# A change to a kernel

A Trainium2 kernel in Tile. Each change is traced through the code before it is run; then its result is given, and at the end why.

## The inputs

From the reference program:

~~~python
D_MODEL = 1024
BATCH = 1
SEQ = 1024
DEPTH = 1
CHUNK = 64
D_MIX = D_MODEL
HEAD_DIM = 64
SGU_WIDTH = D_MIX // 4
SGU_HEADS = SGU_WIDTH // HEAD_DIM
SGU_BLOCK = 128
S5_WIDTH = D_MIX // 4
S5_GROUP = 16
S5_N_GROUPS = S5_WIDTH // S5_GROUP
S5_STATE = 64
S5_DT_MIN = 0.001
S5_DT_MAX = 0.1
ATTN_WIDTH = D_MIX // 2
ATTN_HEADS = ATTN_WIDTH // HEAD_DIM
BAND_CHUNKS = 9
BAND = BAND_CHUNKS * CHUNK
MAX_REL = 256
IN_COLS = 2 * SGU_WIDTH + S5_WIDTH + 3 * ATTN_WIDTH
OUT_NORM_GROUP = 64
N_EXPERT_GROUPS = 4
EXPERTS_PER_GROUP = 4
N_EXPERTS = N_EXPERT_GROUPS * EXPERTS_PER_GROUP
TOP_K = 2
D_EXPERT = D_MODEL // 4
EPS = 1e-6
NEG_INF = -1e30
kernel_name = "hybrid_chunk_causal_parallel_heads_hmoe"
~~~

The reference program's inputs, by name, type and shape:

~~~text
x: float32 [1, 1024, 1024]
norm_mix: float32 [1, 1024]
w_in: float32 [1, 1024, 2304]
sgu_norm: float32 [1, 256]
sgu_w: float32 [1, 4, 128, 128]
sgu_b: float32 [1, 4, 128]
s5_lambda_re: float32 [1, 16, 64]
s5_lambda_im: float32 [1, 16, 64]
s5_log_dt: float32 [1, 16]
s5_b_re: float32 [1, 16, 64, 16]
s5_b_im: float32 [1, 16, 64, 16]
s5_c_re: float32 [1, 16, 16, 64]
s5_c_im: float32 [1, 16, 16, 64]
s5_d: float32 [1, 256]
s5_glu_w: float32 [1, 256, 256]
s5_glu_b: float32 [1, 256]
q_norm: float32 [1, 64]
k_norm: float32 [1, 64]
rel_bias: float32 [1, 8, 513]
out_norm: float32 [1, 1024]
w_out: float32 [1, 1024, 1024]
norm_ffn: float32 [1, 1024]
router_group_w: float32 [1, 1024, 4]
router_group_b: float32 [1, 4]
router_expert_w: float32 [1, 4, 1024, 4]
router_expert_b: float32 [1, 4, 4]
w_gate: float32 [1, 16, 1024, 256]
w_up: float32 [1, 16, 1024, 256]
w_down: float32 [1, 16, 256, 1024]
~~~

## The kernel

This version passes the check below. Parts that the changes do not touch are left out, as marked.

~~~python
import concourse.bass as bass
import concourse.tile as tile
from concourse import mybir
F32 = mybir.dt.float32
F32R = mybir.dt.float32r
BF = mybir.dt.bfloat16
I32 = mybir.dt.int32
AF = mybir.ActivationFunctionType
OP = mybir.AluOpType
AX = mybir.AxisListType
PSUM = bass.MemoryType.PSUM
DRAM = bass.MemoryType.DRAM
S = 1024
D = 1024
KD = 8
NT = 8
NH = 8
NG = 16
NE = 16
EPS = 1e-6
BIG = 1e30
MAGIC_I = 1597463007.0
RND = 12582912.0
SLOTS = 16
FARS = 9
FAR = {"xt", "s5c", "bc_in", "bcm", "s5d", "z5_0", "z5_1", "wsr", "wsh", "vn", "vh", "vl", "oa", "sqa", "w1t", "w1",
       "cs", "cst", "zz", "f5", "w2", "tp5", "yT", "sg5", "sq5", "gluw", "oc", "x2", "h2", "hg", "y", "rwd", "nrel", "zer", "vt"}
def trunk(tc, A, dbg=None, upto="all"):
# ... lines 29 to 31 left out
    def enter(cm):
        stack.append(cm)
        return cm.__enter__()
    consts = enter(tc.tile_pool(name="consts", bufs=1))
    slots = enter(tc.tile_pool(name="slots", bufs=1))
    raws = enter(tc.tile_pool(name="raws", bufs=4))
    small = enter(tc.tile_pool(name="small", bufs=4))
    work = enter(tc.tile_pool(name="work", bufs=2))
    dram = enter(tc.tile_pool(name="dram", bufs=1, space=DRAM))
    region = [None]
    def phase(name):
        if region[0]:
            region[0].__exit__(None, None, None)
            stack.remove(region[0])
        region[0] = tc.tile_pool(name=name, bufs=1, reuse_waits="tile")
        pl = enter(region[0])
        def get(nm, shape, dt=F32, tag="a", bufs=16):
            return pl.tile(shape, dt, name=nm, tag=tag, bufs=bufs)
        return get
    local = phase("proj")
    psum_cm = tc.tile_pool(name="psum", bufs=1, space=PSUM)
    psum = enter(psum_cm)
    def const(name, shape, dt=F32):
        return consts.tile(shape, dt, name=name)
    def slot(name, shape, dt=F32, far=None):
        far = name in FAR if far is None else far
        return slots.tile(shape, dt, name=name, tag="far" if far else "slot", bufs=FARS if far else SLOTS)
    def raw(name, shape, dt=F32):
        return raws.tile(shape, dt, name=name, tag="raw")
    def big(name, shape, dt=F32):
        return psum.tile(shape, dt, name=name, tag="big", bufs=3)
    def acc(name, shape, dt=F32):
        return psum.tile(shape, dt, name=name, tag="acc", bufs=2)
    def bc(ap, shape):
        return ap.to_broadcast(shape)
    def dump(name, view):
        if dbg is not None and name in dbg:
            sp.dma_start(dbg[name], view)
    side = []
    def tick(n=1):
        while n and side:
            try:
                next(side[0])
                n -= 1
            except StopIteration:
                side.pop(0)
    def f32(ap):
        return ap.bitcast(F32)
    def rsqrt_steps(out, ss, n, mean):
        p = out.shape[0]
        h = small.tile([128, 16], F32, name="rq_h", tag="rq_h")
        a = small.tile([128, 16], F32, name="rq_a", tag="rq_a")
        y = small.tile([128, 16], F32, name="rq_y", tag="rq_y")
# ... lines 85 to 96 left out
    def rsqrt(*args):
        for _ in rsqrt_steps(*args):
            pass
    def split(hi, lo, src, eng_lo=None):
        act.activation(hi, src, AF.Copy)
        (eng_lo or dve).tensor_tensor(lo, src, f32(hi), op=OP.subtract)
    def mm3(out, ah, al, bh, bl, first, last):
        pe.matmul(out, ah, bh, start=first, stop=False)
        pe.matmul(out, ah, bl, start=False, stop=False)
        pe.matmul(out, al, bh, start=False, stop=last)
    x = A["x"].rearrange("b s d -> (b s) d")
    xt = {}
    def load_x(tb):
        t = slot("xt", [128, D])
        sp.dma_start(t, x[tb * 128:(tb + 1) * 128, :])
        return t
# ... lines 113 to 116 left out
    def junk():
        return work.tile([128, D], BF, name="junk", tag="w2")
    def bcast_row(name, src, n):
        t = slot(name, [128, n])
        act.dma_start(t, bass.AP(tensor=src.tensor, offset=src.offset, ap=[[0, 128], [1, n]]))
        return t
# ... lines 123 to 141 left out
    def proj(out, sel, w):
        his, los = w
        for k in range(KD):
            mm3(out, hT[k][:, sel], lT[k][:, sel], his[k], los[k], k == 0, k == KD - 1)
    gz = []
    rs = const("rs", [128, NT])
    def sgu_proj(tb):
        a = acc("pj", [128, 512])
        proj(a, slice(tb * 128, (tb + 1) * 128), W["sgu"])
        if tb % 2 == 0:
            gz.append(slot("gz", [128, 2, 512]))
        act.activation(gz[tb // 2][:, tb % 2], a, AF.Gelu_apprx_tanh, scale=rs[:, tb:tb + 1])
    W = {}
    xs = {0: load_x(0), 1: load_x(1)}
    for pr in range(4):
# ... lines 157 to 172 left out
        ss = small.tile([128, 2], F32, name="ssx")
# ... lines 174 to 180 left out
    rd = dram.tile([NT, 128], F32, name="rd")
# ... lines 182 to 199 left out
    def sgu():
        for tq in range(2):
            gq_ = gz[2 * tq:2 * tq + 2]
            sv = small.tile([128, 4], F32, name="sv")
            rv = small.tile([128, 4], F32, name="rv")
# ... lines 205 to 233 left out
            so = small.tile([128, 16], F32, name="so")
            ro = small.tile([128, 16], F32, name="ro")
# ... lines 236 to 241 left out
    def tmp(shape, p=128):
        n = 1
        for q in shape[1:]:
            n *= q
        o = carve["o"]
        carve["o"] = o + n
        assert o + n <= 1024
        v = carve["t"][0:p, o:o + n]
        if len(shape) == 3:
            v = v.rearrange("p (a b) -> p a b", a=shape[1])
        if len(shape) == 4:
            v = v.rearrange("p (a b c) -> p a b c", a=shape[1], b=shape[2])
        return v
# ... lines 255 to 289 left out
    SC = 6.283185
    def angles(eng, cs, mul, g0, ng, n, t1, t2):
        sh = [128, ng, n]
        m = bc(mul[:, None, :], sh)
        eng.tensor_tensor(t1, bc(f32(tH)[:, g0:g0 + ng, None], sh), m, op=OP.mult)
        eng.tensor_scalar(t2, t1, RND, RND, op0=OP.add, op1=OP.subtract)
        eng.tensor_tensor(t1, t1, t2, op=OP.subtract)
        eng.tensor_tensor(t2, bc(tL[:, g0:g0 + ng, None], sh), m, op=OP.mult)
        eng.tensor_tensor(t1, t1, t2, op=OP.add)
        eng.tensor_scalar(t2, t1, RND, RND, op0=OP.add, op1=OP.subtract)
        eng.tensor_tensor(cs[:, 1], t1, t2, op=OP.subtract)
        eng.tensor_scalar(t1, cs[:, 1], 0.25, None, op0=OP.add)
        eng.tensor_scalar(t2, t1, RND, RND, op0=OP.add, op1=OP.subtract)
        eng.tensor_tensor(cs[:, 0], t1, t2, op=OP.subtract)
        act.activation(cs, cs, AF.Sin, scale=SC)
    ak = const("ak", [128, 2, NG, 9])
# ... lines 306 to 347 left out
    bx, by = bc_in[:, 0], bc_in[:, 1]
# ... lines 349 to 363 left out
    lagd = dram.tile([NG, 16, 15 * 16], F32, name="lagd")
# ... lines 365 to 372 left out
    dve.tensor_tensor(dg, bc(d5[:, :, None], [16, NG, 16]), bc(ident[0:16, None, 0:16], [16, NG, 16]), op=OP.mult)
    side.append(sgu())
    z5 = [slot(f"z5_{i}", [128, 8, 8, 16]) for i in range(2)]
    for j in range(8):
        a = acc("pj", [128, 256])
        proj(a, slice(j, S, 8), W["s5"])
        for i in range(2):
            act.activation(z5[i][:, :, 7 - j, :], a[:, i * 128:(i + 1) * 128].rearrange("p (g h) -> p g h", g=8),
                           AF.Copy, scale=r8[:, j:j + 1])
        tick()
    y5 = [slot(f"y5_{i}", [128, 8, 128]) for i in range(2)]
    u5 = [slot(f"u5_{i}", [128, 8, 128]) for i in range(2)]
    def s5():
        for h in range(2):
# ... lines 387 to 389 left out
            act.activation(u5[h], p, AF.Copy)
        yield
        sh = [128, 4, 8, 16]
        t_, w_, tp_, cs_, f_, w2_ = {}, {}, {}, {}, {}, {}
        def powers(b):
            g0 = 4 * b
            t = t_[b] = slot("w1t", [128, 2, 4, 8, 16])
            dve.tensor_tensor(t[:, 0], bc(akr[:, g0:g0 + 4, 0:8, None], sh), bc(P1[:, g0:g0 + 4, None, :], sh), op=OP.mult)
            pool.tensor_tensor(t[:, 1], bc(aki[:, g0:g0 + 4, 0:8, None], sh), bc(P2[:, g0:g0 + 4, None, :], sh), op=OP.mult)
            dve.tensor_tensor(t[:, 0], t[:, 0], t[:, 1], op=OP.add)
        def taps(b):
# ... lines 401 to 414 left out
            tp_[b] = work.tile([128, 4, 128], F32, name="tp5", tag="ohs")
# ... lines 416 to 447 left out
        def outputs(b):
            g0 = 4 * b
            w2 = w2_[b] = slot("w2", [128, 2, 4, 8, 16])
            ar, ai = bc(akr[:, g0:g0 + 4, 1:9, None], sh), bc(aki[:, g0:g0 + 4, 1:9, None], sh)
            p3, p4 = bc(P3[:, g0:g0 + 4, None, :], sh), bc(P4[:, g0:g0 + 4, None, :], sh)
            dve.tensor_tensor(w2[:, 0], ar, p3, op=OP.mult)
            pool.tensor_tensor(w2[:, 1], ai, p4, op=OP.mult)
            dve.tensor_tensor(w2[:, 0], w2[:, 0], w2[:, 1], op=OP.add)
            dve.tensor_copy(w2[0:64, 1], w2[64:128, 0])
            dve.tensor_scalar(w2[64:128, 1], w2[0:64, 0], -1.0, None, op0=OP.mult)
        def result(b):
            g0, w2, f, tp = 4 * b, w2_[b], f_[b], tp_[b]
            py = big("s5y", [128, 4, 8, 16])
            for g in range(4):
                o = py[:, g].rearrange("p i h -> p (i h)")
                for q in range(2):
                    pe.matmul(o, f[:, q, g, :], w2[:, q, g].rearrange("p i h -> p (i h)"), start=(q == 0), stop=False)
                pe.matmul(o, u5[b // 2][:, (g0 + g) % 8, :], tp[:, g, :], start=False, stop=True)
            yo = y5[b // 2][:, :, (b % 2) * 64:(b % 2) * 64 + 64].rearrange("p i (g h) -> p g i h", g=4)
            act.activation(yo, py, AF.Gelu_apprx_tanh)
        powers(0)
        rotation(0)
        yield
        taps(0)
        powers(1)
        yield
        for b in range(4):
            scan(b)
            outputs(b)
            yield
            if b < 3:
                taps(b + 1)
                rotation(b + 1)
            yield
            result(b)
            if b < 2:
                powers(b + 2)
            yield
        act.dma_start(glub, bass.AP(tensor=A["glu_b"].tensor, offset=A["glu_b"].offset, ap=[[0, 128], [1, 256]]))
        gluw = slot("gluw", [128, 2, 256])
        act.dma_start(gluw, A["glu_w"].rearrange("(k p) n -> p k n", p=128))
        for iq in range(2):
# ... lines 490 to 494 left out
            act.activation(yT, p, AF.Copy)
            yield
            a = big("glu", [128, 4, 256])
            for i in range(4):
# ... lines 499 to 503 left out
            for h in range(2):
                pool.tensor_tensor(y5[h][:, 4 * iq:4 * iq + 4, :], y5[h][:, 4 * iq:4 * iq + 4, :],
                                   sg[:, :, h * 128:(h + 1) * 128], op=OP.mult)
            yield
        if dbg is not None and "o_b" in dbg:
            for h in range(2):
                sp.dma_start(dbg["o_b"].rearrange("(c i) n -> c i n", i=8)[:, :, h * 128:(h + 1) * 128], y5[h])
        for h in range(2):
# ... lines 512 to 514 left out
            s5s = small.tile([128, 8, 2], F32, name="s5s")
            r5s = small.tile([128, 8, 2], F32, name="r5s")
            dve.tensor_reduce(s5s, sq, axis=AX.X, op=OP.add)
            rsqrt(r5s.rearrange("p a b -> p (a b)"), s5s.rearrange("p a b -> p (a b)"), 16, 1.0 / 64)
            pool.tensor_tensor(yv, yv, bc(r5s[:, :, :, None], [128, 8, 2, 64]), op=OP.mult)
            yield
    side.append(s5())
    nrel = slot("nrel", [NH, 767])
    act.dma_start(nrel, A["relx"])
    dve.tensor_scalar(nrel, nrel, -1.0, None, op0=OP.mult)
    bd = dram.tile([NH, 128, 767], F32, name="bd")
# ... lines 526 to 528 left out
    def qk_proj(name, w):
        out = []
        for tb in range(NT):
            a = acc("pj", [128, 512])
            proj(a, slice(tb * 128, (tb + 1) * 128), w)
            if tb % 2 == 0:
                out.append(slot(name, [128, 2, 512]))
                s16 = small.tile([128, 2, 8], F32, name="s16")
                r16 = small.tile([128, 2, 8], F32, name="r16")
            act.activation(out[-1][:, tb % 2], a, AF.Copy, scale=rs[:, tb:tb + 1])
            sq = work.tile([128, 512], F32, name="sqk", tag="w2")
            act.activation(sq, a, AF.Square, scale=rs[:, tb:tb + 1])
            dve.tensor_reduce(s16[:, tb % 2], sq.rearrange("p (h c) -> p h c", c=64), axis=AX.X, op=OP.add)
            if tb % 2 == 1:
                rsqrt(r16.rearrange("p a b -> p (a b)"), s16.rearrange("p a b -> p (a b)"), 16, 1.0 / 64)
                ov = out[-1].rearrange("p t (h c) -> p t h c", c=64)
                dve.tensor_tensor(ov, ov, bc(r16[:, :, :, None], [128, 2, 8, 64]), op=OP.mult)
            tick(2 if name == "kt" else 1)
        return out
    kt_ = qk_proj("kt", W["k"])
# ... lines 549 to 556 left out
    def here(name, shape, i):
        return local(name, shape, F32R, tag="x", bufs=6) if i else raws.tile(shape, F32R, name=name, tag="raw")
    def q_T(i):
# ... lines 560 to 564 left out
        for r, rows, other in sides:
            act.activation(q2[rows, r:8:2], pq[rows], AF.Copy, scale=gq[rows])
            if r == 0:
                yield
        for r, rows, other in sides:
            dve.scalar_tensor_tensor(q2[other, r:8:2], pq[rows], gq[rows], f32(q2[rows, r:8:2]),
# ... lines 571 to 590 left out
    for q in range(2):
        t = work.tile([128, 4, 128], F32, name="nb0", tag="ohs")
        sp.dma_start(t, bass.AP(tensor=bv.tensor, offset=bv.offset + q * 4 * 128 * 767 + 639,
                                ap=[[766, 128], [128 * 767, 4], [1, 128]]))
        pool.memset(t[0:64, :, 64:128], BIG)
        nb0.append(t)
    vt = []
    for tb in range(NT):
        if tb in (2, 3, 4):
            for _ in (k_T, q_T, k_T)[tb - 2](int(tb == 4)) or ():
                pass
        a = acc("pj", [128, 512])
        proj(a, slice(tb * 128, (tb + 1) * 128), W["v"])
        if tb % 2 == 0:
            vt.append(slot("vt", [128, 2, 512]))
        act.activation(vt[-1][:, tb % 2], a, AF.Copy, scale=rs[:, tb:tb + 1])
        tick()
    tick(100)
    local = phase("attn")
    nbias = []
    for h in range(NH):
        t = local("nbias", [128, 640], tag="nb", bufs=8)
        sp.dma_start(t, bass.AP(tensor=bv.tensor, offset=bv.offset + h * 128 * 767 + 127, ap=[[766, 128], [1, 640]]))
        pool.memset(t[0:64, 576:640], BIG)
        pool.memset(t[64:128, 0:64], BIG)
        nbias.append(t)
    def scores(i, hs):
        j0 = max(0, i - 4)
# ... lines 619 to 621 left out
        ps = big("ps", [128, 1024])
        st = local("st", [128, 640], tag="st", bufs=4)
        mn = small.tile([128, 4], F32, name="mn")
        at = [off] if len(hs) == 1 else [512 * (h % 2) + n * (q // 2) for q, h in enumerate(hs)]
# ... lines 626 to 638 left out
    def soft(i, hs, ps, st, mn):
        n = (min(i, 4) + 1) * 128
        for q, h in enumerate(hs):
            v = st[:, q * n:q * n + n]
            act.activation(v, v, AF.Exp, scale=-1.0, bias=mn[:, q:q + 1], accum_out=ols[i][:, h:h + 1])
    ols, pos = {}, {}
    def swap(i, hs, ps, st, mn):
        nb = len(hs) * (min(i, 4) + 1)
        pp = ps[:, 0:640].rearrange("p (b q) -> p b q", b=5)
        for b in range(nb):
            pe.transpose(pp[:, b], st[:, b * 128:(b + 1) * 128], ident)
        ph = local("pth", [128, 5, 128], F32R, tag="pth", bufs=2)
        pl = local("ptl", [128, 5, 128], F32R, tag="ptl", bufs=2)
        split(ph[:, :nb], pl[:, :nb], pp[:, :nb])
        return i, hs, ph, pl
    def weighted(i, hs, ph, pl):
# ... lines 655 to 663 left out
        if hs[-1] % 4 == 3:
            oT = work.tile([64, 4, 128], F32, name="ocT", tag="w2")
            act.activation(oT, po, AF.Copy)
            return i, hs[-1] // 4, oT
    def finish(i, hh, oT):
        p2 = acc("po2", [128, 4, 64])
        for q in range(4):
            pe.transpose(p2[:, q], oT[:, q], ident[0:64, 0:64])
        rl = small.tile([128, 4], F32, name="rl")
        dve.reciprocal(rl, ols[i][:, 4 * hh:4 * hh + 4])
        dve.tensor_tensor(oc[i // 2][:, i % 2, hh * 256:hh * 256 + 256].rearrange("p (h c) -> p h c", c=64), p2,
                          bc(rl[:, :, None], [128, 4, 64]), op=OP.mult)
    oTb, woh, wol, rwo, oT = [], [], [], [], {}
    gffn = br = wr = wr2 = None
    def ssm_T(h, q):
        p = acc("oTbp", [128, 4, 128])
        for i in range(4):
            pe.transpose(p[:, i], y5[h][:, 4 * q + i], ident)
        if q == 0:
            oTb.append((slot(f"oTbh{h}", [128, S], F32R), slot(f"oTbl{h}", [128, S], F32R, far=True)))
        oh, ol = (t.rearrange("p (c i) -> p i c", i=8)[:, 4 * q:4 * q + 4] for t in oTb[h])
        split(oh, ol, p)
    def o_norm(p_):
        s16 = small.tile([128, 2, 8], F32, name="s16")
        r16 = small.tile([128, 2, 8], F32, name="r16")
        for t in range(2):
            sq = work.tile([128, 512], F32, name="sqc", tag="w2")
            act.activation(sq, oc[p_][:, t], AF.Square)
            yield
            dve.tensor_reduce(s16[:, t], sq.rearrange("p (h c) -> p h c", c=64), axis=AX.X, op=OP.add)
            yield
        yield from rsqrt_steps(r16.rearrange("p a b -> p (a b)"), s16.rearrange("p a b -> p (a b)"), 16, 1.0 / 64)
        for t in range(2):
            ov = oc[p_][:, t].rearrange("p (h c) -> p h c", c=64)
            pool.tensor_tensor(ov, ov, bc(r16[:, t, :, None], [128, 8, 64]), op=OP.mult)
    def o_T(tb, ks, get, psum_):
        if ks.start == 0:
            oT[tb] = [get(n_, [128, 6, 128], F32R) for n_ in ("oTh", "oTl")]
        p = psum_("oTp", [128, ks.stop - ks.start, 128])
        for k in range(ks.start, ks.stop):
            src = oa[tb // 4][:, tb % 4, k * 128:(k + 1) * 128] if k < 2 else \
                oc[tb // 2][:, tb % 2, (k - 2) * 128:(k - 1) * 128]
            pe.transpose(p[:, k - ks.start], src, ident)
        split(oT[tb][0][:, ks], oT[tb][1][:, ks], p)
    def w_out_load(k):
        rwo.append(raw("rwo", [128, D]))
        sp.dma_start(rwo[k], A["w_out"][k * 128:(k + 1) * 128, :])
    def w_out_split(k, get, eng=None):
        if k >= len(rwo):
            w_out_load(k)
        h = get("woh", [128, D], F32R)
        l = get("wol", [128, D], F32R)
        act.activation(h, rwo[k], AF.Copy, scale=gout[:, k:k + 1])
        (eng or dve).scalar_tensor_tensor(l, rwo[k], gout[:, k:k + 1], f32(h), op0=OP.mult, op1=OP.subtract)
        woh.append(h)
        wol.append(l)
    def out_steps(h):
        nonlocal gffn, br, wr, wr2
# ... lines 722 to 730 left out
        if h == 7:
            gffn = bcast_row("gffn", A["norm_ffn"], D)
            wr = work.tile([128, KD, 20], F32, name="wr", tag="ohs")
# ... lines 734 to 736 left out
    def v_split(p_, ts):
        sh = [128, 2, 512]
        if ts.start == 0:
            vs[p_] = slot("v_h", sh, F32R), local("v_l", sh, F32R, tag="x", bufs=6) if p_ == 3 else \
                slot("v_l", sh, F32R, far=p_ == 2)
        h, l = vs[p_]
        if p_:
            pool.tensor_copy(h, vt[p_])
            pool.tensor_tensor(l, vt[p_], f32(h), op=OP.subtract)
        else:
            split(h[:, ts], l[:, ts], vt[p_][:, ts])
# ... lines 748 to 751 left out
    with tc.manual_schedule(engines=four):
        plan = [(i, tuple(range(h, h + g))) for i in range(NT) for g in ({0: 4, 1: 2}.get(i, 1),) for h in range(0, NH, g)]
        prep, sc, sw, fin, last = None, {}, {}, None, len(plan)
        for n in range(last + 3):
# ... lines 756 to 761 left out
            if n < last:
                if h == 0:
                    ols[i] = small.tile([128, 8], F32, name="ol")
# ... lines 765 to 781 left out
            if i < NT and i % 2 == 0 and h == 0:
                oc.append(slot("oc", [128, 2, 512]))
            if (i, h) in ((0, 4), (1, 2), (2, 5), (2, 6)):
                ssm_T(i // 2, int((i, h) in ((1, 2), (2, 6))))
            if i in (2, 4, 6) and h == 4:
                side.append(o_norm(i // 2 - 1))
            tick(2 if i >= NT - 1 else 1)
            if i == 7:
                out_steps(h)
        finish(*fin)
        tick(100)
    if dbg is not None and "o_c" in dbg:
        for q in range(4):
# ... lines 795 to 797 left out
    h2d = dram.tile([S, D], F32, name="h2d")
    lg = const("lg", [128, NT, 20])
    def room(name, shape, dt=F32):
        return slot(name, shape, dt, far=True)
    wgu, wd = A["w_gu"], A["w_down"]
    class Expert:
        def __init__(self, e):
            self.e = e
            self.g = {}
            self.d = {}
        def fetch_gu(self, i, get, q=sp):
            t = get("rwg", [128, D])
            q.dma_start(t.rearrange("p (k c) -> p k c", k=2),
                        wgu[self.e].rearrange("(p k) c -> p k c", k=8)[:, 2 * i:2 * i + 2, :])
            self.g[i] = [t]
        def fetch_gu4(self, get, q=sp):
            for i in range(4):
                self.fetch_gu(i, get, q)
        def fetch_d2(self, q=sp):
            for r in range(2):
                t = raw("rwd", [128, D])
                q.dma_start(t, wd[self.e, r * 128:(r + 1) * 128, :])
                self.d[r] = [t]
        def hi(self, which, i, get=slot):
            pc = getattr(self, which)[i]
            pc.append(get(which + "h", [128, D], F32R))
            act.activation(pc[1], pc[0], AF.Copy)
        def lo(self, which, i, eng, get=None):
            pc = getattr(self, which)[i]
            t = (get or (local if which == "g" else room))(which + "l", [128, D], F32R)
            eng.tensor_tensor(t, pc[0], f32(pc[1]), op=OP.subtract)
            pc[0] = t
        def gu(self, k, r):
            l, h = self.g[k // 2]
            return [t[:, (k % 2) * 512:(k % 2) * 512 + 512].rearrange("p (m c) -> p m c", m=2)
                    [:, :, r * 128:(r + 1) * 128] for t in (h, l)]
        def dn(self, r, ns):
            l, h = self.d[r]
            return h[:, ns], l[:, ns]
    order = [4 * (i % 4) + i // 4 for i in range(NE)]
    X = [Expert(e) for e in order]
    xrs, x2s, x2p, x2T, r1s, lgp, accs = {}, {}, {}, {}, {}, {}, {}
    def o_load(tb):
        xrs[tb] = slot("xr", [128, D])
        sp.dma_start(xrs[tb], x[tb * 128:(tb + 1) * 128, :])
    def o_mm(tb, nb, ks):
        oh, ol_ = oT[tb]
        tsl = slice(tb * 128, (tb + 1) * 128)
        ns = slice(nb * 512, nb * 512 + 512)
        for k in ks:
            if k == 0:
                accs[nb] = acc("pj", [128, 512])
            if k in (2, 3):
                ah, al = oTb[k - 2][0][:, tsl], oTb[k - 2][1][:, tsl]
            else:
                kk = k if k < 2 else k - 2
                ah, al = oh[:, kk], ol_[:, kk]
            mm3(accs[nb], ah, al, woh[k][:, ns], wol[k][:, ns], k == 0, k == KD - 1)
            if k == KD - 1:
                if nb == 0:
                    x2s[tb] = slot("x2", [128, D], far=False)
                dve.tensor_tensor(x2s[tb][:, ns], accs[nb], xrs[tb][:, ns], op=OP.add)
    def x2_T(tb, q):
        if q == 0:
            x2p[tb] = big("x2p", [128, KD, 128])
            x2T[tb] = [slot(n_, [128, KD, 128], F32R) for n_ in ("x2Th", "x2Tl")]
            r1s[tb] = small.tile([128, 6], F32, name="r1")
        ks = slice(4 * q, 4 * q + 4)
        for k in range(4 * q, 4 * q + 4):
            pe.transpose(x2p[tb][:, k], x2s[tb][:, k * 128:(k + 1) * 128], ident)
        act.activation(junk()[:, 0:512], x2s[tb][:, q * 512:q * 512 + 512], AF.Square, accum_out=r1s[tb][:, q:q + 1])
        split(x2T[tb][0][:, ks], x2T[tb][1][:, ks], x2p[tb][:, ks])
        if q == 0:
            dve.tensor_scalar(r1s[tb][:, 0:1], r1s[tb][:, 0:1], D * EPS, None, op0=OP.add)
    def x2_norm(tb, between=None):
        e0, s1, h, hk, a, y = (r1s[tb][:, i:i + 1] for i in range(6))
        dve.tensor_scalar(h, s1, e0, 1.0 / D, op0=OP.add, op1=OP.mult)
        dve.tensor_scalar(y.bitcast(I32), h.bitcast(I32), -0.5, MAGIC_I, op0=OP.mult, op1=OP.add)
        dve.tensor_scalar(hk, h, -1.0 / 8192, None, op0=OP.mult)
        for hh, c in ((h, -3.0), (h, -12.0), (hk, 0.09375)):
            if c > 0 and between:
                between()
            dve.scalar_tensor_tensor(a, y, hh, y, op0=OP.mult, op1=OP.mult)
            dve.scalar_tensor_tensor(y, a, c, y, op0=OP.add, op1=OP.mult)
        r1s[tb] = y
    def logits(tb):
        a = lgp[tb] = big("lgp", [128, 512])
        for k, low in [(k, 0) for k in range(KD - 1)] + [(k, 1) for k in range(KD)] + [(KD - 1, 0)]:
            n = 20 if low else 40
            pe.matmul(a[0:n, 0:128], wr2[:, k, 0:n], x2T[tb][low][:, k], start=(k == 0 and not low),
                      stop=(k == KD - 1 and not low))
    def logits_T(tb):
        a = lgp[tb]
        ls = small.tile([40, 128], F32, name="ls", bufs=2)
        dve.tensor_copy(ls, a[0:40, 0:128])
        pe.transpose(a[:, 256:296], ls, ident[0:40, 0:40])
    def logits_add(tb):
        a = lgp[tb]
        dve.scalar_tensor_tensor(lg[:, tb], a[:, 256:276], r1s[tb], br, op0=OP.mult, op1=OP.add)
        dve.scalar_tensor_tensor(lg[:, tb], a[:, 276:296], r1s[tb], lg[:, tb], op0=OP.mult, op1=OP.add)
    def x2_out(tb):
        tsl = slice(tb * 128, (tb + 1) * 128)
        sp.dma_start(out[tsl, :], x2s[tb])
        if dbg is not None and "x2" in dbg:
            sp.dma_start(dbg["x2"][tsl, :], x2s[tb])
    h2s = {}
    def h2_in(tb, q):
        if q == 0:
            h2s[tb] = slot("h2", [128, D])
        cs = slice(q * 512, q * 512 + 512)
        pool.tensor_tensor(h2s[tb][:, cs], x2s[tb][:, cs], gffn[:, cs], op=OP.mult)
    def h2_out(tb):
        h2 = h2s[tb]
        for q in range(2):
            cs = slice(q * 512, q * 512 + 512)
            act.activation(h2[:, cs], h2[:, cs], AF.Copy, scale=r1s[tb])
        sp.dma_start(h2d[tb * 128:(tb + 1) * 128, :], h2)
    def rt(name, shape, dt=F32):
        return consts.tile(shape, dt, name=name)
# ... lines 917 to 942 left out
    EARLY = NT - 2
    exs, rkp = {}, []
    def choose(ts):
        T = ts.stop - ts.start
        if ts.start == 0:
            carve["t"] = slot("rtc", [128, 1024])
        carve["o"] = 0
        v = lg[:, ts].rearrange("p t (a c) -> p t a c", c=4)
        sh = [128, T, 5, 4]
        cm = tmp([128, T * 5, 16]).rearrange("p a (i j) -> p a i j", i=4)
        mx = tmp([128, T, 5])
        ex = tmp(sh)
        vf = v.rearrange("p t a c -> p (t a) c")
        sq = [128, T * 5, 4, 4]
        rank = tmp([128, T * 5, 4])
        dve.tensor_tensor(cm, bc(vf[:, :, None, :], sq), bc(vf[:, :, :, None], sq), op=OP.subtract)
        dve.tensor_reduce(mx, v, axis=AX.X, op=OP.max)
        dve.tensor_tensor(cm, cm, bc(thr[:, None], sq), op=OP.is_gt)
        dve.tensor_tensor(ex, v, bc(mx[:, :, :, None], sh), op=OP.subtract)
        dve.tensor_reduce(rank, cm, axis=AX.X, op=OP.add)
        act.activation(ex, ex, AF.Exp)
        rv = rank.rearrange("p (t a) c -> p t a c", a=5)
        ohg = tmp([128, T, 4])
        dve.tensor_scalar(ohg, rv[:, :, 0], 0.0, None, op0=OP.is_equal)
        s4_ = [128, T, 4, 4]
        dve.scalar_tensor_tensor(sel[:, ts].rearrange("p t (g e) -> p t g e", g=4), rv[:, :, 1:5], 2.0,
                                 bc(ohg[:, :, :, None], s4_), op0=OP.is_lt, op1=OP.mult)
        exs[ts.start] = ex
    def places_in(ts):
        if not rkp:
            rkp.append(big("rkp", [128, 2, 512]))
        T = ts.stop - ts.start
        pf = rkp[0][:, 0 if ts.start == 0 else 1, 0:T * NE]
        base = tmp([128, T, NE])
        dve.scalar_tensor_tensor(base, sel[:, ts], -1.0, bc(tix[:, ts, None], [128, T, NE]), op0=OP.add, op1=OP.mult)
        sf = sel[:, ts].rearrange("p t e -> p (t e)")
        if ts.start == 0:
            pe.matmul(pf, tri, sf, start=True, stop=False)
            for s_ in range(1, T):
                pe.matmul(pf[:, s_ * NE:], ones, sf[:, :(T - s_) * NE], start=False, stop=(s_ == T - 1))
        else:
            for t in range(T):
                o = pf[:, t * NE:(t + 1) * NE]
                for s_ in range(ts.start + t):
                    pe.matmul(o, ones, sel[:, s_], start=(s_ == 0), stop=False)
                pe.matmul(o, tri, sel[:, ts.start + t], start=False, stop=True)
        dve.tensor_tensor(rk[:, ts], pf.rearrange("p (t e) -> p t e", e=NE), base, op=OP.add)
    def gates(ts):
        T = ts.stop - ts.start
        ex = exs[ts.start]
        g, m = gat[:, ts], meta[:, ts]
        gs = tmp([128, T, 2])
        dve.tensor_reduce(gs[:, :, 0], ex[:, :, 0], axis=AX.X, op=OP.add)
        dve.tensor_tensor(g.rearrange("p t (a c) -> p t a c", c=4), ex[:, :, 1:5],
                          sel[:, ts].rearrange("p t (a c) -> p t a c", c=4), op=OP.mult)
        dve.tensor_reduce(gs[:, :, 1], g, axis=AX.X, op=OP.add)
        dve.tensor_tensor(gs[:, :, 0], gs[:, :, 0], gs[:, :, 1], op=OP.mult)
        dve.reciprocal(gs[:, :, 0], gs[:, :, 0])
        dve.tensor_tensor(g, g, bc(gs[:, :, 0:1], [128, T, NE]), op=OP.mult)
        dve.tensor_copy(m[:, :, :, 2], g)
        dve.tensor_tensor(g, g, m[:, :, :, 2], op=OP.subtract)
        dve.tensor_copy(m[:, :, :, 3], g)
        dve.tensor_tensor(g, g, m[:, :, :, 3], op=OP.subtract)
        dve.tensor_copy(m[:, :, :, 4], g)
    def bank():
        return ps2.tile([128, 512], F32, name="hp")
    def spots(tiles, cols, tag):
        n_ = len(tiles)
        mp = bank()[:, 256:266].rearrange("p (i m) -> p i m", i=2)[:, :n_, cols]
        for i, c in enumerate(tiles):
            for t in range(NT):
                pe.matmul(mp[:, i], c.oh[:, t], meta[:, t, c.ex.e, cols], start=(t == 0), stop=(t == NT - 1))
        mt = small.tile([128, 2, 6], F32, name=tag, tag="mt", bufs=8)[:, :n_]
        dve.tensor_copy(mt[:, :, cols], mp)
        return mt
    def index(tiles, mt):
        ix = small.tile([128, 2, 1], I32, name="ix", bufs=8)[:, :len(tiles)]
        dve.tensor_tensor(ix, mt[:, :, 0:1], mt[:, :, 1:2], op=OP.add)
        for i, c in enumerate(tiles):
            c.ix = ix[:, i]
    def weight(tiles, mt):
        dve.tensor_tensor(mt[:, :, 5:6], mt[:, :, 2:3], mt[:, :, 3:4], op=OP.add)
        dve.tensor_tensor(mt[:, :, 5:6], mt[:, :, 5:6], mt[:, :, 4:5], op=OP.add)
        for i, c in enumerate(tiles):
            c.gate = mt[:, i, 5:6]
    def places(tiles):
        mt = spots(tiles, slice(0, 5), "mt")
        index(tiles, mt)
        weight(tiles, mt)
    def pair_find(x_):
        sh = [128, NT, 128]
        x_.oh = work.tile(sh, BF, name="ohp", tag="ohs")
        dve.tensor_tensor(x_.oh, bc(sio[:, None, :], sh), bc(rkm[:, :, x_.e:x_.e + 1], sh), op=OP.is_equal)
    def pair_meta(x_):
        m = rkc[:, :, x_.e]
        x_.pm = small.tile([128, NT, 2, 5], BF, name="pm", bufs=2)
        for c in range(2):
            pool.tensor_tensor(x_.pm[:, :, c], meta[:, :, x_.e, 0:5], bc(m[:, :, c:c + 1], [128, NT, 5]), op=OP.mult)
    def pair_places(x_, b):
        mp = b[:, 256:266].rearrange("p (i m) -> p i m", i=2)
        for t in range(NT):
            pe.matmul(mp, x_.oh[:, t], x_.pm[:, t], start=(t == 0), stop=(t == NT - 1))
        mt = small.tile([128, 2, 6], F32, name="mt", tag="mt", bufs=8)
        dve.tensor_copy(mt[:, :, 0:5], mp)
        return mt
    class Tile:
        def __init__(self, ex, rke=None):
            self.ex, self.rke = ex, rke
            self.hg = self.th = self.y = None
            self.py = {}
        def find(self, ts=slice(0, NT)):
            if ts.start == 0:
                self.oh = work.tile([128, NT, 128], BF, name="ohs", tag="ohs")
            sh = [128, ts.stop - ts.start, 128]
            dve.tensor_tensor(self.oh[:, ts], bc(sio[:, None, :], sh), bc(self.rke[:, ts], sh), op=OP.is_equal)
        def gather(self):
            if not self.hg:
                self.room()
            pool.indirect_dma_start(out=self.hg, out_offset=None, in_=h2d[:, :],
                                    in_offset=bass.IndirectOffsetOnAxis(ap=self.ix, axis=0))
        def room(self):
            self.hg = slot("hg", [128, D])
        def rows(self, q):
            if q == 0:
                self.hp = [None, None]
            self.hp[q] = ps2.tile([128, 4, 128], F32, name=f"hgp{q}")
            for k in range(4):
                pe.transpose(self.hp[q][:, k], self.hg[:, 4 * q + k:D:8], ident)
        def rows_hi(self, q):
            if q == 0 and not self.th:
                self.th, self.tl = (slot(n_, [128, KD, 128], F32R) for n_ in ("hgh", "hgl"))
            act.activation(self.th[:, 4 * q:4 * q + 4], self.hp[q], AF.Copy)
        def rows_lo(self, q):
            ks = slice(4 * q, 4 * q + 4)
            dve.tensor_tensor(self.tl[:, ks], self.hp[q], f32(self.th[:, ks]), op=OP.subtract)
        def rows_split(self, q):
            self.rows_hi(q)
            self.rows_lo(q)
        def gate_up(self, r, k0=0, k1=KD):
            if k0 == 0:
                self.a = ps2.tile([128, 2, 128], F32, name="gup", bufs=2)
                if r == 0:
                    self.a0 = self.a
            for k in range(k0, k1):
                mm3(self.a, self.th[:, k], self.tl[:, k], *self.ex.gu(k, r), k == 0, k == KD - 1)
        def silu(self, r):
            a = self.a if r else self.a0
            if r == 0:
                self.sg, self.hh = {}, {}
            self.sg[r] = work.tile([128, 2, 128], F32, name="sg", tag="w2")
            act.activation(self.sg[r][:, 0], a[:, 0], AF.Silu)
        def gated(self, r):
            a = self.a if r else self.a0
            dve.scalar_tensor_tensor(self.sg[r][:, 1], a[:, 1], self.gate, self.sg[r][:, 0], op0=OP.mult, op1=OP.mult)
        def hid(self, r):
            if r == 0:
                self.hb = bank()
                self.p2 = self.hb[:, 0:256].rearrange("p (r c) -> p r c", r=2)
            pe.transpose(self.p2[:, r], self.sg[r][:, 1], ident)
        def hid_hi(self, r):
            self.hh[r] = work.tile([128, 2, 128], F32R, name="hh", tag="hh", bufs=4)
            act.activation(self.hh[r][:, 0], self.p2[:, r], AF.Copy)
        def hid_lo(self, r):
            dve.tensor_tensor(self.hh[r][:, 1], self.p2[:, r], f32(self.hh[r][:, 0]), op=OP.subtract)
        def hid_split(self, r):
            self.hid_hi(r)
            self.hid_lo(r)
        def down(self, r, nb):
            ns = (slice(0, 512), slice(512, 768), slice(768, 1024))[nb]
            if r == 0:
                self.py[nb] = ps2.tile([128, ns.stop - ns.start], F32, name=f"yp{nb}"), ns
            mm3(self.py[nb][0], self.hh[r][:, 0], self.hh[r][:, 1], *self.ex.dn(r, ns), r == 0, r == 1)
        def copy(self, nb):
            if nb == 0 and not self.y:
                self.y = slot("y", [128, D])
            p, ns = self.py[nb]
            if nb == 1:
                dve.tensor_copy(self.y[:, ns], p)
            else:
                act.activation(self.y[:, ns], p, AF.Copy)
        def put(self):
            pool.indirect_dma_start(out=out[:, :], out_offset=bass.IndirectOffsetOnAxis(ap=self.ix, axis=0),
                                    in_=self.y, in_offset=None, compute_op=OP.add)
        def whole(self):
# ... lines 1127 to 1130 left out
            self.gate_up(0)
            self.silu(0)
            self.gated(0)
            self.gate_up(1, 0, 6)
            self.hid(0)
            self.hid_split(0)
            self.gate_up(1, 6)
            self.silu(1)
            self.gated(1)
            for nb in range(3):
                self.down(0, nb)
# ... lines 1142 to 1146 left out
            self.put()
    def ranks(e):
        return rk[:, :, e:e + 1]
    T0 = [Tile(x_, ranks(x_.e)) for x_ in X]
    T1 = [Tile(x_) for x_ in X]
    early, late = slice(0, EARLY), slice(EARLY, NT)
    o_load(0)
    with tc.manual_schedule(engines=four | {mybir.EngineType.SP}):
        for tb in range(NT):
# ... lines 1156 to 1165 left out
                split(wr2[:, :, 0:20], wr2[:, :, 20:40], wr)
                o_T(1, slice(0, 6), local, big)
                for _ in o_norm(3):
                    pass
                continue
            o_mm(tb, 0, range(4))
            if tb == 1:
                x2_T(0, 0)
                h2_in(0, 0)
            x2_T(po, 1)
            h2_in(po, 1)
            x2_out(po)
            x2_norm(po)
# ... lines 1179 to 1181 left out
            if tb == NT - 1:
                for i in (2, 3):
                    X[0].hi("g", i)
                    X[0].lo("g", i, dve if i == 3 else pool)
                X[0].fetch_d2()
            o_mm(tb, 0, range(4, KD))
            logits(po)
            h2_out(po)
            o_mm(tb, 1, range(4))
            logits_T(po)
            logits_add(po)
            if 0 < tb < NT - 1:
                o_T(tb + 1, slice(0, 6), local, big)
            if tb == NT - 2:
                for i in (0, 1):
                    X[0].hi("g", i, room)
                    X[0].lo("g", i, dve if i else pool, room)
                choose(early)
            if tb == NT - 1:
                places_in(early)
                T0[0].find(early)
                gates(early)
            x2_T(tb, 0)
            h2_in(tb, 0)
            o_mm(tb, 1, range(4, KD))
        x2_T(tb, 1)
        h2_in(tb, 1)
        X[1].fetch_gu4(local)
        x2_out(tb)
        X[1].fetch_d2()
        logits(tb)
        x2_norm(tb, lambda: logits_T(tb))
        h2_out(tb)
        X[2].fetch_gu(0, local)
        X[2].fetch_gu(1, local)
        logits_add(tb)
        choose(late)
        places_in(late)
        T0[0].find(late)
    psum_cm.__exit__(None, None, None)
    stack.remove(psum_cm)
    ps2 = enter(tc.tile_pool(name="ps2", bufs=1, space=PSUM))
    with tc.manual_schedule(engines=four):
        mt = spots([T0[0]], slice(0, 2), "mt")
        index([T0[0]], mt)
        T0[0].gather()
        act.activation(one, one, AF.Silu)
        gates(late)
        dve.tensor_scalar(rka, rk, 1.0 / 128, -63.5 / 128, op0=OP.mult, op1=OP.add)
        dve.tensor_scalar(rka, rka, RND, RND, op0=OP.add, op1=OP.subtract)
        dve.scalar_tensor_tensor(rkm, rka, -128.0, rk, op0=OP.mult, op1=OP.add)
        sh = [128, NT, NE, 2]
        dve.tensor_tensor(rkc, bc(rka[:, :, :, None], sh), bc(sio[:, None, None, 0:2], sh), op=OP.is_equal)
        mt = spots([T0[0]], slice(2, 5), "mg")
        pair_meta(X[1])
        pair_find(X[1])
        weight([T0[0]], mt)
        mt = pair_places(X[1], bank())
        index((T0[1], T1[1]), mt)
        weight((T0[1], T1[1]), mt)
        T0[1].gather()
        T1[0].rke = small.tile([128, NT, 1], F32, name="re_", bufs=2)
        dve.tensor_scalar(T1[0].rke, ranks(order[0]), -128.0, None, op0=OP.add)
        T1[0].find()
        places([T1[0]])
        for q in range(2):
            T0[0].rows(q)
            T0[0].rows_split(q)
        X[2].fetch_gu(2, local, act)
        X[2].fetch_gu(3, local, act)
        X[0].hi("d", 0)
        cnp = bank()[:, 256:256 + NE]
        for t in range(NT):
            pe.matmul(cnp, ones, sel[:, t], start=(t == 0), stop=(t == NT - 1))
        dve.tensor_copy(cnt, cnp)
    def count(n, **k):
        return nc.values_load(cnt[0:1, order[n]:order[n] + 1], min_val=0, max_val=S, **k)
    def second(n):
        with tc.If(count(n, engines=(mybir.EngineType.Pool,)) > 128):
            T1[n].gather()
    second(0)
    with tc.manual_schedule(engines=four):
        for n, e in enumerate(order):
            t, x_ = T0[n], X[n]
            x1, t1 = (X[n + 1], T0[n + 1]) if n + 1 < NE else (None, None)
            x2_, t2 = (X[n + 2], T0[n + 2]) if n + 2 < NE else (None, None)
            def ahead(i):
                if n + 3 < NE:
                    X[n + 3].fetch_gu(i, local)
            v = count(n)
            x_.hi("d", 1)
            for r in range(2):
                x_.lo("d", r, dve, room if n else local)
            if x2_:
                x2_.fetch_d2()
            if x1:
                x1.hi("g", 0)
                if t2:
                    pair_meta(x2_)
                    pair_find(x2_)
                x1.lo("g", 0, pool)
                ahead(0)
                x1.hi("g", 1)
                x1.lo("g", 1, pool)
                ahead(1)
            t.gate_up(0)
            t.silu(0)
            t.gated(0)
            if x1:
                x1.hi("g", 2)
                x1.lo("g", 2, dve)
                ahead(2)
                x1.hi("g", 3)
            t.gate_up(1, 0, 6)
            t.hid(0)
            t.gate_up(1, 6)
            t.hid_split(0)
            if x1:
                x1.lo("g", 3, dve)
                ahead(3)
            t.silu(1)
            t.gated(1)
            if t1:
                t1.rows(0)
                t1.rows(1)
                t1.rows_hi(0)
                t1.rows_hi(1)
            if t2:
                mt = pair_places(x2_, t.hb)
            if t1:
                t1.rows_lo(0)
            t.down(0, 0)
            t.hid(1)
            t.hid_split(1)
            if x1:
                x1.hi("d", 0)
            if t2:
                index((t2, T1[n + 2]), mt)
                weight((t2, T1[n + 2]), mt)
                t2.gather()
            if t1:
                second(n + 1)
                t1.rows_lo(1)
            for nb in (1, 2):
                t.down(0, nb)
            for nb in range(3):
                t.down(1, nb)
                t.copy(nb)
            t.put()
            with tc.If(v > 128):
                T1[n].whole()
                with tc.If(v > 256):
                    r_ = small.tile([128, NT, 1], F32, name="re_", bufs=2)
                    dve.tensor_scalar(r_, ranks(e), -128.0, None, op0=OP.add)
                    with tc.For_i(256, v, 128):
                        dve.tensor_scalar(r_, r_, -128.0, None, op0=OP.add)
                        more = Tile(X[n], r_)
                        more.hg, more.th, more.tl, more.y = (getattr(T1[n], a_) for a_ in ("hg", "th", "tl", "y"))
                        more.find()
                        places([more])
                        more.gather()
                        more.whole()
# ... lines 1344 to 1372 left out
def kernel(**inputs):
# ... lines 1374 to 1377 left out
    for name, a in layout(inputs).items():
        arrays[f"in_{name}"] = a
        A[name] = nc.dram_tensor(f"in_{name}", a.shape, mybir.dt.from_np(a.dtype), kind="ExternalInput").ap()
    A["out"] = nc.dram_tensor("out_0", (S, D), F32, kind="ExternalOutput").ap()
# ... lines 1382 to 1387 left out
~~~

## The check

Each version is built for the chip and then run in the instruction-level simulator with its race detector on. The run must end, and the outputs must be finite and agree with the reference within bounds. A version can fail by a data race, a semaphore race, a deadlock, NaN or inf, wrong values, a read of memory that it has not written, or a refusal by the build. The simulator fills memory that was never written with NaN and refuses most reads of bytes that still belong to an earlier tile. Tile gives a tile its slot at its first write; tiles of one tag take their slots in the order in which the code first writes them, while other ready work may be reordered; a deadlock over slots is found when the kernel is built. The race detector takes semaphore waits and drains, with what follows from them, as order. Queue order serves between TensorE's matmuls and transposes, except in the row-tile case below; on another engine it does not order a compute instruction's write after an earlier compute instruction's read, whatever the distance. It also counts as data races, when nothing orders them, two engines on one PSUM bank and 32-partition quadrant, reads included; two matmuls from different row tiles of one tiling mode into one bank and quadrant; and two Pool instructions in which different Q7 cores both read or both write the same 16 partitions, the cores being counted from each operand's start partition. A wait on an engine's compute instruction covers its earlier compute instructions. Most reads of SBUF or PSUM bytes last written under another tensor's name are refused, padding included.

## Change 1, to the kernel above

~~~diff
--- before.py
+++ after.py
@@ -1197,10 +1197,10 @@
                     X[0].hi("g", i, room)
                     X[0].lo("g", i, dve if i else pool, room)
                 choose(early)
+                gates(early)
             if tb == NT - 1:
                 places_in(early)
                 T0[0].find(early)
-                gates(early)
             x2_T(tb, 0)
             h2_in(tb, 0)
             o_mm(tb, 1, range(4, KD))
@@ -1240,10 +1240,6 @@
         index((T0[1], T1[1]), mt)
         weight((T0[1], T1[1]), mt)
         T0[1].gather()
-        T1[0].rke = small.tile([128, NT, 1], F32, name="re_", bufs=2)
-        dve.tensor_scalar(T1[0].rke, ranks(order[0]), -128.0, None, op0=OP.add)
-        T1[0].find()
-        places([T1[0]])
         for q in range(2):
             T0[0].rows(q)
             T0[0].rows_split(q)
@@ -1259,7 +1255,6 @@
     def second(n):
         with tc.If(count(n, engines=(mybir.EngineType.Pool,)) > 128):
             T1[n].gather()
-    second(0)
     with tc.manual_schedule(engines=four):
         for n, e in enumerate(order):
             t, x_ = T0[n], X[n]
@@ -1296,11 +1291,17 @@
             t.hid(0)
             t.gate_up(1, 6)
             t.hid_split(0)
+            t.silu(1)
+            t.gated(1)
+            if n == 0:
+                T1[0].rke = small.tile([128, NT, 1], F32, name="re_", bufs=2)
+                dve.tensor_scalar(T1[0].rke, ranks(e), -128.0, None, op0=OP.add)
+                T1[0].find()
+                places([T1[0]])
+                second(0)
             if x1:
                 x1.lo("g", 3, dve)
                 ahead(3)
-            t.silu(1)
-            t.gated(1)
             if t1:
                 t1.rows(0)
                 t1.rows(1)
~~~

### Trace

1. The diff, hunk by hunk.
 - Hunk 1: `gates(early)` moves from trip `tb == NT - 1` to trip `tb == NT - 2`, directly after `choose(early)`. It touches `gat`, `meta`, `sel`, `exs[0]` and one `tmp` carve.
 - Hunk 2: the `T1[0].rke`, `find` and `places` block leaves the prologue. It touches `small` tag `re_`, `work` tag `ohs`, PSUM name `hp` and tags `mt` and `ix`.
 - Hunk 3: `second(0)` leaves the gap between the two scheduled regions.
 - Hunk 4: inside expert trip n, `silu(1)` and `gated(1)` come before `x1.lo("g", 3, dve)`. For n == 0 the removed block and `second(0)` are inserted there, after `hid_split(0)` and before `t.hid(1)`.

2. Hunk 1, inputs. At tb = 6, `logits_add(po)` with po = 5 precedes `choose(early)`, which covers tiles 0 to 5. `choose` writes `sel[:, 0:6]` and `exs[0]`, which is all that `gates` reads of its results. The allocations of `gat` and `meta` are in lines left out, so only their order before the loop's calls can be presumed.

3. Hunk 1, carve space. With T = 6: cm 480, mx 30, ex 120, rank 120, ohg 24, sum 774. Then gs takes 12 and base 96, giving 882 of 1024. The two swap places but do not overlap. `choose(late)` resets the carve only after both are finished in program order, and Tile tracks that hazard.

4. Does the SBUF tag `ohs` (2 buffers) still rotate? Old order: T0[0].oh, ohp of X[1], T1[0].oh, ohp of X[2]. New order: T0[0].oh in slot 0, X[1] in slot 1, X[2] in slot 0, T1[0].oh in slot 1. X[1]'s last reader, `pair_places(X[1], bank())`, is in the prologue, so slot 1 is free for T1[0]. X[3] at n = 1 takes slot 0 after `pair_places(x2_, t.hb)` of n = 0. This rotation holds.

5. What does `places([T1[0]])` take in PSUM? `spots` opens with `mp = bank()[:, 256:266]`, and `bank()` is `ps2.tile([128, 512], F32, name="hp")` from a pool with `bufs=1`. Bank count of ps2: hgp0 and hgp1 make 2, `gup` with `bufs=2` makes 2, yp0 to yp2 make 3, hp makes 1. That is 8, the whole of PSUM, which has 8 banks of 2 KiB per partition according to the Trainium skill's PSUM page. So `hp` has exactly one slot.

6. Who holds that slot at the insertion point, with n = 0? `t.hid(0)` ran `self.hb = bank()` and its transpose is the first write, so T0[0].hb owns the slot. Earlier prologue users (the `spots`, pair and `cnp` banks) were all read out before it.

7. When is T0[0].hb released? Its accessors after the inserted block are `mt = pair_places(x2_, t.hb)` (PE writes columns 256:266, DVE copies them), `t.hid(1)` (PE writes `self.p2[:, 1]`) and `t.hid_split(1)` (ACT and DVE read it). The release depends on all accessors, so it cannot come before these.

8. Order on PE for n = 0: `hid(0)`, the rest of `gate_up(1)`, then the eight `spots` matmuls into the new hp tile, then t1's row transposes, then `pair_places` and `hid(1)`. The region is a manual schedule covering the engines in `four`, so this written order is kept on the PE queue. The first `spots` matmul needs the slot of T0[0].hb; that slot is freed only after `pair_places` and `hid(1)`, which stand behind this matmul on PE. The cycle is closed, and no runtime value enters it. In the old code `places([T1[0]])` ran before `hid(0)`, so no live hb was in the way.

9. Could another slot rescue it? Only `hp` serves `bank()`, and step 5 leaves no spare bank.

10. The remaining places. `sg[1]` uses tag `w2` with 2 buffers; `sg[0]` was last read by `hid(0)`, already issued, and `hh` has its own four buffers, so the `silu(1)` move is harmless. `T1[0].gate` and `ix` use tags of 8 buffers. `second(0)` gathers after `index`, and `T1[0].hg` is still filled before `T1[0].whole()` at the trip's end. Another `second` call already sits in this region, so the nesting adds nothing new in kind.

11. Weighing: hunk 1, the `ohs` rotation and the `silu` move close. The `hp` slot cycle of step 8 is certain on every schedule that keeps the written PE order, and it would be found when the kernel is built. The forecast is a deadlock over slots, met before any simulation.

Verdict before the run: it deadlocks (chance of passing: 4 in 100).

### Result

The version deadlocked.

~~~text
DeadlockException: Deadlock detected!
Tile hp_6154 (needed by I-6155, InstMatmult from kernel.py::1014) is waiting for a slot of tag 'hp' (without tag= or offset=, a tile's tag is its name) of pool 'ps2' (bufs=1); all of that tag's slots are held by hp_6136.
Tile rwd_6543 (needed by I-6544, InstDMACopy from kernel.py::819) is waiting for a slot of tag 'raw' of pool 'raws' (bufs=4); all of that tag's slots are held by rwd_5860, rwd_5862, rwd_6060, rwd_6062.
If the tiles on a line above must be live at the same time, raise bufs= for their tag or give some of them another tag.
  line 1383, in kernel: with tile.TileContext(nc) as tc:
~~~

## Trying a fix

Step 8 found this: hp_6154, wanted by matmul I-6155 of `places([T1[0]])`, waits for hp_6136, which is `t.hb`. The rwd_6543 wait, for one of four raw slots, likely follows from that stall. The repair must place the block after `t.hid_split(1)`, the last use of `t.hb`.

~~~diff
--- before.py
+++ after.py
@@ -1294,10 +1294,4 @@
             t.silu(1)
             t.gated(1)
-            if n == 0:
-                T1[0].rke = small.tile([128, NT, 1], F32, name="re_", bufs=2)
-                dve.tensor_scalar(T1[0].rke, ranks(e), -128.0, None, op0=OP.add)
-                T1[0].find()
-                places([T1[0]])
-                second(0)
             if x1:
                 x1.lo("g", 3, dve)
@@ -1315,4 +1309,10 @@
             t.hid(1)
             t.hid_split(1)
+            if n == 0:
+                T1[0].rke = small.tile([128, NT, 1], F32, name="re_", bufs=2)
+                dve.tensor_scalar(T1[0].rke, ranks(e), -128.0, None, op0=OP.add)
+                T1[0].find()
+                places([T1[0]])
+                second(0)
             if x1:
                 x1.hi("d", 0)
~~~

At the new place every access to `t.hb` stands earlier on PE, ACT and DVE, so the single `hp` slot can pass to `spots` and then to trip 1. `T1[0].hg` is still first written before the `hg` of `T0[2]`, so the far tag keeps its order, and `ohs` has a free slot. The new risk is `second(0)` as a block inside the region while `yp0` is open, but `second(1)` already stands in that state. A pass is likely. Chance of passing: 87 in 100.

The patched version passed the check.

The run confirms that the slot cycle was the fault and that the version passes once the block follows `t.hid_split(1)`; it was not run on a chip. The patch cures the fault and keeps the block in trip 0, but gives up its place directly after `t.gated(1)`. Before `t.hid(0)` would also avoid the live `hb`, so the forecast's "must place the block after `t.hid_split(1)`" is too strict; that place was not run. The forecast's "and then to trip 1" skips `T1[0].whole()`, whose `hid(0)` comes first in the code. The moves of `gates(early)` and `silu(1)` passed only together with the rest.

## Why change 1 failed

The rule is that a tag's one slot is released only after all accessors of its tile, so in a region whose order is kept an accessor may not stand behind the matmul that waits for the slot on the same queue. It comes from the code, Tile's release rule and the deadlock message. In the passing original, `places` ran in the prologue, before `hid(0)` had made `hb` live.

On a chip. The build stops while the instructions are being ordered, so no program exists and nothing reaches a chip.

The trace in hindsight. The forecast of the deadlock was right. Steps 5 to 8 decide it. The bank count recounts to 8 (2 + 2 + 3 + 1), and the carve sums to 774, then 882 of 1024.

Step 4 leaves out `more.find()`, which stands at the end of trip 0 and first writes another `ohs` tile before that of X[3]. So its statement that X[3] takes slot 0 is not settled, though the deadlock does not turn on it. Step 8 leaves `down(0, 0)` out of its PE list, which changes nothing. It also leans on `four`, whose definition is not printed, to hold PE. Step 2 rests partly on the unseen allocations of `gat` and `meta`.

The first result settles the slot cycle alone. The patched version then ran with the early `gates`, the `ohs` rotation and the moved `silu` in place, and passed with all of them together. The trace did not foresee the second message line about `raw`, and that wait did not return once the cycle was gone.

To carry over. When a block that allocates from a tag is moved within or into a region whose order is kept, list the tiles holding the tag's slots at the new place and every later accessor of them. If every slot's tile has an accessor that stands behind the new tile's first write on the same queue, or that waits for that write through other instructions, no slot can be freed.
